# A change to a kernel

A Trainium2 kernel in raw Bass. Each change is traced through the code before it is run; then its result is given, and at the end why.

## The inputs

From the reference program:

~~~python
D_MODEL = 1024
BATCH = 1
SEQ = 2048
DEPTH = 1
DEC_BATCH = 1
DEC_SEQ = 64
PAST_LEN = 256
CHUNK = 64
N_META = 16
HEAD_DIM = 64
SWA_HEADS = 8
SWA_KV_HEADS = 2
SWA_GROUP = SWA_HEADS // SWA_KV_HEADS
WINDOW = 128
WINDOW_CHUNKS = WINDOW // CHUNK
DIFF_HEADS = 4
DIFF_V_DIM = 2 * HEAD_DIM
SWA_Q_W = SWA_HEADS * HEAD_DIM
SWA_KV_W = SWA_KV_HEADS * HEAD_DIM
DIFF_QK_W = DIFF_HEADS * 2 * HEAD_DIM
DIFF_V_W = DIFF_HEADS * DIFF_V_DIM
PROJ_W = SWA_Q_W + 2 * SWA_KV_W + 2 * DIFF_QK_W + DIFF_V_W
MIX_W = SWA_Q_W + DIFF_V_W
D_FF = -(-8 * D_MODEL // (3 * 256)) * 256
ROPE_THETA = 10000.0
NORM_EPS = 1e-6
Q_BLOCK = 128
ATTN_SCALE = HEAD_DIM ** -0.5
kernel_name = 'hymba_swa_sink_diff_attn_stream_step'
_drawn_inputs = setup_inputs
def setup_inputs(seed: int = 0) -> dict:
    key = jax.random.key(seed)
    ks = jax.random.split(key, 24)
    nrm = jax.random.normal
    f32 = jnp.float32
    swa_rows = min(WINDOW, PAST_LEN)
    return {
        'x_prompt': nrm(ks[0], (BATCH, SEQ, D_MODEL), f32),
        'x_sample': nrm(ks[1], (DEC_BATCH, DEC_SEQ, D_MODEL), f32),
        'cache_swa_k': nrm(ks[2], (DEPTH, DEC_BATCH, N_META + swa_rows, SWA_KV_HEADS, HEAD_DIM), f32),
        'cache_swa_v': nrm(ks[3], (DEPTH, DEC_BATCH, N_META + swa_rows, SWA_KV_HEADS, HEAD_DIM), f32),
        'cache_diff_k': nrm(ks[4], (DEPTH, DEC_BATCH, N_META + PAST_LEN, DIFF_HEADS, 2, HEAD_DIM), f32),
        'cache_diff_v': nrm(ks[5], (DEPTH, DEC_BATCH, N_META + PAST_LEN, DIFF_HEADS, DIFF_V_DIM), f32),
        'meta_tokens': nrm(ks[6], (N_META, D_MODEL), f32),
        'norm_mix_g': 1.0 + 0.02 * nrm(ks[7], (DEPTH, D_MODEL), f32),
        'w_in': nrm(ks[8], (DEPTH, D_MODEL, PROJ_W), f32) * D_MODEL ** -0.5,
        'attn_sinks': 0.5 * nrm(ks[9], (DEPTH, SWA_HEADS), f32),
        'lambda_q1': 0.1 * nrm(ks[10], (DEPTH, HEAD_DIM), f32),
        'lambda_k1': 0.1 * nrm(ks[11], (DEPTH, HEAD_DIM), f32),
        'lambda_q2': 0.1 * nrm(ks[12], (DEPTH, HEAD_DIM), f32),
        'lambda_k2': 0.1 * nrm(ks[13], (DEPTH, HEAD_DIM), f32),
        'subln_g': 1.0 + 0.02 * nrm(ks[14], (DEPTH, DIFF_V_DIM), f32),
        'w_out': nrm(ks[15], (DEPTH, MIX_W, D_MODEL), f32) * MIX_W ** -0.5,
        'norm_ffn_g': 1.0 + 0.02 * nrm(ks[16], (DEPTH, D_MODEL), f32),
        'w_gate': nrm(ks[17], (DEPTH, D_MODEL, D_FF), f32) * D_MODEL ** -0.5,
        'w_up': nrm(ks[18], (DEPTH, D_MODEL, D_FF), f32) * D_MODEL ** -0.5,
        'w_down': nrm(ks[19], (DEPTH, D_FF, D_MODEL), f32) * D_FF ** -0.5,
        'final_norm_g': 1.0 + 0.02 * nrm(ks[20], (D_MODEL,), f32),
    }
def setup_inputs(seed=0):
    import zlib
    import numpy as np
    out = dict(_drawn_inputs(seed))
    spreads = {}
    factors = {'attn_sinks': 26.12,
     'lambda_q1': 8.0,
     'subln_g': 5.259,
     'norm_ffn_g': 4.312,
     'final_norm_g': 8.667}
    for name, (base, spread) in spreads.items():
        noise = np.random.default_rng([zlib.crc32(name.encode()), seed]).standard_normal(out[name].shape)
        drawn = base * np.exp(spread * noise) if base else spread * noise
        out[name] = __import__('jax').numpy.asarray(drawn.astype(out[name].dtype))
    for name, factor in factors.items():
        out[name] = (out[name] * factor).astype(out[name].dtype)
    return out
~~~

## The kernel

This version passes the check below. Parts that the changes do not touch are left out, as marked.

~~~python
import math
from contextlib import ExitStack
import numpy as np
import concourse.bass as bass
from concourse import mybir
f32 = mybir.dt.float32
f16 = mybir.dt.float16
bf16 = mybir.dt.bfloat16
i32 = mybir.dt.int32
ACT = mybir.ActivationFunctionType
ALU = mybir.AluOpType
AX = mybir.AxisListType
RMAX = bass.bass_isa.ReduceOp.max
P = 128
D = 1024
KC = D // P
SEQ = 2048
META = 16
DEC = 64
# ... lines 20 to 23 left out
GRP = HS // KVS
HDIF = 4
HC = 2 * HDIF
VD = 2 * HD
# ... lines 28 to 31 left out
PROJ = 2304
NT = SEQ // P
TS = NT
NTT = NT + 1
# ... lines 36 to 40 left out
NKT = NT + 4
VW = VD + 1
# ... lines 43 to 45 left out
        self.nc, self.dram, self.ctx, self.sems = nc, dram, ctx, []
    def sb(self, name, shape, dt, ctx=None):
        return (ctx or self.ctx).enter_context(self.nc.sbuf_tensor(name, shape, dt))
# ... lines 49 to 51 left out
        self.sems.append(self.nc.alloc_semaphore(name=name))
# ... lines 53 to 64 left out
def pow2(nc, link, out, field, tmp_f, tmp_i, src_f, mult, add, lo=1.0, hi=254.0):
# ... lines 66 to 76 left out
 S_O, S_OA, S_OD, S_F7, S_NAI, S_EG) = range(34)
# ... lines 78 to 96 left out
        self.bank, self.before = {}, {}
# ... lines 98 to 113 left out
def phase_project(g, KV, WHL, K1, VH, VL):
    nc, dram = g.nc, g.dram
    with ExitStack() as ctx:
# ... lines 117 to 143 left out
        W32 = KV[:, 0:2 * KC * PROJ].bitcast(f32).rearrange("p (k n) -> p k n", k=KC)
# ... lines 145 to 166 left out
        at = (3 + NKT + 8) * HC * P + HC * (HD + 2)
# ... lines 168 to 173 left out
        SP = [g.ps(f"ws_ps{n}", [P, 512], f32, ctx) for n in range(2)]
# ... lines 175 to 177 left out
        col = lambda c: SC[:, c:c + 1]
# ... lines 179 to 192 left out
        s_ok, e_ok, pl_ok, av_ok, d_step, f_step, o_out = (
# ... lines 194 to 198 left out
        w_in = [s(f"w_chunk_in{k}") for k in range(KC)]
# ... lines 200 to 209 left out
        rows = lambda j: slice(tile_at(j) * P, (tile_at(j) + 1) * P)
        z_stores = lambda j: 16 * (0 if j < 0 else 8 + 2 * j + (2 if j == NT else 0))
        INIT = 17
        with nc.Block() as block:
# ... lines 214 to 369 left out
            def _(pool):
# ... lines 371 to 374 left out
                def rstd(j):
                    pool.wait_ge(stat_ok, j + 1)
                    nc.gpsimd.tensor_tensor(ST[:, 1:2], ST[:, 0:1], ST[:, 5:6], ALU.add).then_inc(pool_step, 1)
                    pool.wait_ge(pool_step, 2 * j + 1)
                    nc.gpsimd.tensor_tensor(ST[:, 2:3], ST[:, 1:2], ST[:, 4:5], ALU.pow).then_inc(pool_step, 1)
                    pool.wait_ge(pool_step, 2 * j + 2)
                    pool.wait_ge(lo_ok, j)
                    nc.gpsimd.tensor_tensor(ST[:, 3:4], ST[:, 2:3], ST[:, 6:7], ALU.mult).then_inc(rs_ok, 1)
# ... lines 383 to 704 left out
            def _(act):
# ... lines 706 to 811 left out
                def exps(j, u):
                    S = SP[u % 2][:, :].rearrange("p (h n) -> p h n", h=GRP)
# ... lines 814 to 1076 left out
                keep_busy(64)
LAG = 3
# ... lines 1079 to 1084 stand in the diff
META_LO = slice(META_ROWS - META, META_ROWS)
class Unit:
    def __init__(self, k, g, c, kind, blocks, rows, parts, cols, buf):
        self.k, self.g, self.c, self.kind, self.blocks, self.rows, self.parts, self.cols, self.buf = (
# ... lines 1089 to 1091 left out
        self.index, self.stage, self.n, self.h = index, stage, n, h
# ... lines 1093 to 1136 left out
        self.units, self.first, self.last = [], [], {}
# ... lines 1138 to 1177 left out
        self.at = [[] for _ in range(self.K)]
# ... lines 1179 to 1222 left out
        return self.first.index(k) if k in self.first[1:-1] else None
def phase_differential(g, WHL, K1, VH, VL):
    nc, dram = g.nc, g.dram
    plan = DiffPlan()
    units, groups, K = plan.units, plan.groups, plan.K
    with ExitStack() as ctx:
# ... lines 1229 to 1250 left out
        SP = [g.ps(f"ds_ps{n}", [P, 512], f32, ctx) for n in range(2)]
        OP = [g.ps(f"do_ps{c}", [P, 2, 512], f32, ctx) for c in range(2)]
        SC = g.SC
        col = lambda c: SC[:, c:c + 1]
# ... lines 1255 to 1265 left out
        n_stages = len(plan.stage_first) - 1
# ... lines 1267 to 1271 left out
        with nc.Block() as block:
            @block.sync
            def _(sp):
                def load_q1(stage):
                    gr = groups[4 * stage]
                    for q in range(gr.nq):
                        r = (gr.tile0 + q) * P
                        sp.dma_start(Q1[stage % 2][:, :, q * P:(q + 1) * P],
                                     g.q1[r:r + P, :].rearrange("p (h n) -> p h n", n=P)).then_inc(q_in[stage % 2], 16)
                def load_ql(stage):
                    gr = groups[4 * stage]
                    for q in range(gr.nq):
                        r = (gr.tile0 + q) * P
                        sp.dma_start(QL[stage % 2][:, q, :, 0:HD], g.ql[r:r + P, :].rearrange("p (h d) -> p h d", d=HD))\
                            .then_inc(ql_in[stage % 2], 16)
# ... lines 1287 to 1299 left out
                for stage in range(n_stages):
                    for h in range(HDIF):
                        if h == HDIF - 1 and stage + 2 < n_stages:
                            sp.wait_ge(s_ok, plan.stage_first[stage + 1])
                            load_q1(stage + 2)
                            sp.wait_ge(t2_ok, 4 * stage + 4)
                            if stage == 0:
# ... lines 1307 to 1312 stand in the diff
            @block.gpsimd
            def _(pool):
# ... lines 1315 to 1486 left out
            def _(pe):
# ... lines 1488 to 1508 left out
                def scores(u):
# ... lines 1510 to 1514 left out
                    if u.k in plan.stage_first:
                        stage = plan.stage_first.index(u.k)
# ... lines 1517 to 1532 left out
                def values(u):
# ... lines 1534 to 1537 left out
                    first = u.k == plan.first[gr.index] or u.k - 1 == plan.last[gr.index, 0]
# ... lines 1539 to 1583 left out
PAIRS = FF // (2 * P)
NORM_BEHIND = 2
ORDER = (0, 4, 1, 5, 2, 6, 3, 7, 16, 8, 12, 9, 13, 10, 14, 11, 15)
Q0 = 9
HALF = (4 * P, 4 * P + DEC // 2)
NC7 = 7 * KC // 2
A_HALF1 = 4 * P + DEC
STEPS = 14
(F_G, F_GI, F_ACT, F_CU, F_D, F_YI) = range(6)
# ... lines 1593 to 1598 left out
D_PAIRS = PAIRS - 1
# ... lines 1600 to 1602 left out
(X1, X2, X3, X4) = range(4)
def down_slots():
    def phase(first, second):
        for tp in (0, 2):
# ... lines 1607 to 1612 left out
SLOTS = down_slots()
# ... lines 1614 to 1621 left out
def norm_unit(q):
    if q < 8:
        return q // 2, q % 2
    return (4, 0) if q == 8 else (5 + (q - Q0) // 2, (q - Q0) % 2)
def turn_at(q, n):
    k = 2 * q + n - 5 if q < Q0 else 2 * (q - Q0) + n + 15
    if k < 0 or k == 15:
        return None
    return k // 4, k % 4
def turn_column(u):
    if u < 4:
        return u * P, P
    return (4 * P, DEC // 2) if u == 4 else ((u - 5) * P, P)
def phase_output_ffn(g, U, H, N):
    nc, dram = g.nc, g.dram
    with ExitStack() as ctx:
# ... lines 1638 to 1644 stand in the diff
        SH, SL = (at16(48128, D), at16(29696, D)), (at16(49152, D), at16(30720, D))
        mt = lambda at: [at16(at + 1024 * n, KC * P).rearrange("p (k n) -> p k n", k=KC) for n in range(2)]
        MT = ((mt(50176), mt(52224)), (mt(31744), mt(33792)))
        NF = (at32(23552, D), at32(25600, D))
# ... lines 1649 to 1667 left out
        def temp(n, k, w):
            if n < PAIRS:
                return at32(42240 + 1024 * k, w)
            if (n - PAIRS) % 2 == 0:
                return at32(29696 + 576 * k, w)
            return at32((46080 + 576 * k) if k < 9 else (36032 + 576 * (k - 9)), w)
        SI = lambda n, w: temp(n, 0, w)
        P1 = lambda n, x, w: temp(n, 1 + x, w)
        U2 = lambda n, x, w: temp(n, 3 + x, w)
        U3 = lambda n, x, w: temp(n, 5 + x, w)
        SUM = lambda n, k, w: temp(n, 7 + k, w)
        NV = [[N[:, h * NC7 * HALF[e]:(h + 1) * NC7 * HALF[e]].rearrange("p (c n) -> p c n", c=NC7) for h in range(2)]
              for e in range(2)]
        ST = g.sb("h_stats", [P, 8], f32, ctx)
        FS = g.sb("final_stats", [P, 3, NTT], f32, ctx)
        PS = g.sb("pair_scales", [P, PAIRS, 6], f32, ctx)
        GX = g.sb("gain_scale", [P, 2], f32, ctx)
        ML = g.sb("pair_max", [P, 4], f32, ctx)
        ME = g.sb("pair_max_all", [P, 4], f32, ctx)
        FE = g.sb("pair_fields", [P, 12], f32, ctx)
        FI = g.sb("pair_fields_int", [P, 6], i32, ctx)
        BK = [g.ps(f"bank{n}", [P, 512], f32, ctx) for n in range(8)]
        TM = [BK[4 + n][:, :].bitcast(f16) for n in range(2)]
# ... lines 1691 to 1693 left out
        col = lambda c: SC[:, c:c + 1]
        ps = lambda i, c: PS[:, i, c:c + 1]
        s = lambda n: g.sem("o_" + n)
        m_in, wo_hi, wo_lo, gb_in, wo_st, wo_back, rows_moved = (
            s(n) for n in ("mix_in", "w_out_hi", "w_out_lo", "gain_in", "w_out_stored", "w_out_back", "rows_moved"))
        x_in = [s(f"x_in{n}") for n in range(9)]
        w_in = [s(f"w_out_in{k}") for k in range(KC)]
# ... lines 1701 to 1708 left out
        (gu_max, gu_all, gu_sc, d_max, d_all, d_sc, ws_ok, gw_hi, gw_lo, d_hi, d_lo, y_ok, h_ok, step) = (
            s(n) for n in ("gu_max", "gu_max_all", "gu_scales", "down_max", "down_max_all", "down_scales", "weight_sums",
# ... lines 1711 to 1719 stand in the diff
        g_in, sq_ok, step_p, rs_ok, n_ok = (s(n) for n in ("gain_in", "squares", "pool_step", "rstd", "y_final"))
        stored = [s(f"stored{n}") for n in range(9)]
# ... lines 1722 to 1730 left out
        y_base = lambda e, i: 16 * i if e == 0 else 16 * PAIRS + 30 * i
# ... lines 1732 to 1746 left out
        def basis_region(tp, x):
            return hrow(8 + tp + (4 if x in (X3, X4) else 0))[:, half[1 if x in (X2, X4) else 0]]
        with nc.Block() as block:
            @block.sync
            def _(sp):
# ... lines 1752 to 1757 left out
                    sp.dma_start(M[og(q)], g.mix[t * P:(t + 1) * P, :]).then_inc(m_in, 16)
                def load_rows(q):
# ... lines 1760 to 1765 stand in the diff
                        sp.wait_ge(ws_ok, 4 * i - 1 + c)
                        sp.wait_ge(gw_lo, 7 * (i - 1) + (1, 6)[c])
# ... lines 1768 to 1775 left out
                def store_slot(i, j):
                    sp.wait_ge(gw_lo, 7 * i + j + 1)
                    sp.dma_start(g.gw[i, j], at16(SLOT_AT[j], 2048)).then_inc(gw_st[j], 16)
# ... lines 1779 to 1782 left out
                def slot_back(i, j):
# ... lines 1784 to 1790 left out
                    sp.dma_start(at16(SLOT_AT[j], 2048), g.gw[i, j]).then_inc(gw_back[j], 16)
                def down_back(i):
# ... lines 1793 to 1796 left out
                    else:
                        sp.wait_ge(y_ok, y_base(1, i - 1) + AFTER_B)
                    for h, V in enumerate((DH1, DL1)):
                        sp.dma_start(V, g.wd[i, h].rearrange("p (f n) -> p f n", f=2)).then_inc(d_back, 16)
                def quarter(i, n):
                    if n < 3:
                        sp.wait_ge(tl_ok, 4 * i)
# ... lines 1804 to 1806 left out
                    else:
                        sp.wait_ge(tl_ok, 4 * i + 1)
# ... lines 1809 to 1815 left out
                    else:
                        sp.dma_start(dram["y_sample"], hrow(t)[0:DEC, :]).then_inc(stored[hs(t)], 16)
# ... lines 1818 to 1824 stand in the diff
                        sp.dma_start(GB, g.gain_row.broadcast_to([P, D])).then_inc(gb_in, 16)
# ... lines 1826 to 1828 left out
                sp.wait_ge(wo_lo, KC)
# ... lines 1830 to 1841 left out
                sp.dma_start(GN, dram["final_norm_g"].broadcast_to([P, D])).then_inc(g_in, 16)
# ... lines 1843 to 1888 left out
                for i in range(1, PAIRS):
                    more, sums = i + 1 < PAIRS, i < D_PAIRS
# ... lines 1891 to 1904 left out
            def _(pool):
# ... lines 1906 to 1908 left out
                def rstd(q):
                    pool.wait_ge(sqo_ok, q + 1)
                    nc.gpsimd.tensor_tensor(ST[:, 1:2], ST[:, 0:1], ST[:, 5:6], ALU.add).then_inc(step_o, 1)
                    pool.wait_ge(step_o, 2 * q + 1)
                    nc.gpsimd.tensor_tensor(ST[:, 2:3], ST[:, 1:2], ST[:, 4:5], ALU.pow).then_inc(step_o, 1)
                    pool.wait_ge(step_o, 2 * q + 2)
                    pool.wait_ge(nf_ok, q)
                    nc.gpsimd.tensor_tensor(ST[:, 3:4], ST[:, 2:3], ST[:, 6:7], ALU.mult).then_inc(rso_ok, 1)
# ... lines 1917 to 1932 left out
                def max_gate_up(i):
                    pool.wait_ge(gu_max, i + 1)
                    nc.gpsimd.partition_all_reduce(ME[:, 0:2], ML[:, 0:2], P, RMAX).then_inc(gu_all, 1)
# ... lines 1936 to 1938 left out
                def weight_sums(i):
                    if i == 0:
                        pool.wait_ge(yo_ok, 2 * Q0)
                        pool.wait_ge(wo_st, 32)
# ... lines 1943 to 1948 stand in the diff
                    nc.gpsimd.tensor_tensor(XS[1], XS[3], quad(0, 0), ALU.subtract).then_inc(ws_ok, 1)
                    pool.wait_ge(ws_ok, 4 * i + 3)
                    nc.gpsimd.tensor_tensor(XS[2], quad(0, 1), XS[1], ALU.subtract).then_inc(ws_ok, 1)
                def down_sums(i, b):
                    if b:
                        pool.wait_ge(q_in[3], 16 * (i + 1))
                        pool.wait_ge(tw_ok, 4 * i + 3)
                        nc.gpsimd.tensor_tensor(TX, TZ, TX, ALU.subtract).then_inc(tw_ok, 1)
# ... lines 1957 to 1959 left out
                    nc.gpsimd.tensor_tensor(TY, TX, TY, ALU.subtract).then_inc(tw_ok, 1)
                    pool.wait_ge(tw_ok, 4 * i + 1)
# ... lines 1962 to 1967 stand in the diff
                    left, right, how = ((a21, a22, ALU.add), (a11, a21, ALU.subtract), (sums[0], a11, ALU.subtract),
                                        (sums[2], a12, ALU.subtract))[k]
                    if k == 0:
                        pool.wait_ge(mul_ok, 4 * n + 4)
                    if k > 1:
                        pool.wait_ge(s_ok, 4 * (n - PAIRS) + (None, None, 1, 3)[k])
                    nc.gpsimd.tensor_tensor(sums[k], left, right, how).then_inc(s_ok, 1)
                def row_factor(n):
                    pool.wait_ge(sq_ok, n + 1)
# ... lines 1977 to 1989 stand in the diff
                        max_gate_up(i + 1)
                    max_down(i)
                    if i < 2:
                        max_gate_up(i + 1)
# ... lines 1994 to 2003 left out
                for n in range(PAIRS, PAIRS + 2 * D_PAIRS):
                    i, b = (n - PAIRS) // 2, (n - PAIRS) % 2
# ... lines 2006 to 2011 stand in the diff
            def _(dve):
                link = Chain(dve, step)
                fe = lambda c: FE[:, c:c + 1]
                def mix_lo(q):
                    dve.wait_ge(mh_ok, q + 1)
                    if q:
                        dve.wait_ge(tm_ok, q)
                    m, hi, lo = M[og(q)], SH[og(q)], SL[og(q)]
                    nc.vector.scalar_tensor_tensor(lo[:, half[0]], m[:, half[0]], col(S_A), hi[:, half[0]], ALU.mult, ALU.subtract)
                    nc.vector.scalar_tensor_tensor(lo[:, half[1]], m[:, half[1]], DSC, hi[:, half[1]],
                                                   ALU.mult, ALU.subtract).then_inc(ml_ok, 1)
# ... lines 2023 to 2027 left out
                def residual(q, n):
# ... lines 2029 to 2033 left out
                    nc.vector.scalar_tensor_tensor(out, YO[n][0][:, :], col(S_OA), out, ALU.mult, ALU.add).then_inc(a_ok, 1)
                    dve.wait_ge(a_ok, 2 * q + n + 1)
                    nc.vector.scalar_tensor_tensor(out, YO[n][1][:, :], col(S_OD), out, ALU.mult, ALU.add).then_inc(ho_ok, 1)
                def norm_row(q):
                    u, m = norm_unit(q)
                    dve.wait_ge(rso_ok, q + 1)
                    if q == 8:
                        dve.wait_ge(d_lo, 2 * PAIRS)
                    if u:
                        dve.wait_ge(xh_ok, 4 * u - 2)
                        dve.wait_ge(t_ok, 4 * u)
                    if q == 0:
                        dve.wait_ge(gb_ok, 1)
                    nc.vector.scalar_tensor_tensor(NF[m], hrow(ORDER[q]), ST[:, 3:4], GB, ALU.mult, ALU.mult).then_inc(nf_ok, 1)
                def row_lo(u, m):
                    dve.wait_ge(xh_ok, 4 * u + m + 1)
                    e = 0 if u < 4 else 1
                    c, x = (slice(0, 1024), NF[0]) if m == 0 else (slice(1024, 1536), NF[1][:, half[1]])
                    if m > 1:
                        c, x = slice(1024 * m - 512, 1024 * m + 512), TC[e][:, 1024 * m - 2048:1024 * m - 1024]
                        dve.wait_ge(t_ok, 4 * u + 2 * m - 2)
                    if m == 1 and u == 4:
                        dve.wait_ge(rows_moved, 16)
                    if u:
                        dve.wait_ge(tn_ok, 4 * (u - 1) + m + 1)
                    nc.vector.tensor_tensor(NHL[e][1][:, c], x, NHL[e][0][:, c], ALU.subtract).then_inc(xl_ok, 1)
                def turned_lo(u, b):
                    dve.wait_ge(tn_ok, 4 * u + b + 1)
                    e = 0 if u < 4 else 1
                    c, w = turn_column(u)
                    k = slice(8 * b, min(8 * b + 8, NC7))
                    v = TN[1].rearrange("p (k n) -> p k n", k=KC)
                    nc.vector.tensor_copy(NV[e][1][:, k, c:c + w], v[:, 0:k.stop - k.start, 0:w]).then_inc(n_lo, 1)
                def max_gate_up(i, c):
                    dve.wait_ge(gu_in[c], 32 * (i + 1))
                    if c == 0 and i:
                        dve.wait_ge(gu_sc, i)
                    last = nc.vector.tensor_reduce(ML[:, c:c + 1], F[:, c, :, :, :].rearrange("p w k n -> p w (k n)"), AX.XY, ALU.max,
                                                   apply_absolute_value=True)
                    if c == 1:
                        last.then_inc(gu_max, 1)
# ... lines 2075 to 2093 left out
                def gate_up_scales(i):
                    dve.wait_ge(gu_all, i + 1)
# ... lines 2096 to 2103 stand in the diff
                    link(nc.vector.tensor_copy(FI[:, 0:4], FE[:, 0:4]))
                    nc.vector.tensor_scalar(PS[:, i, 0:4].bitcast(i32), FI[:, 0:4], 23, None, ALU.arith_shift_left).then_inc(gu_sc, 1)
                def down_scales(i):
# ... lines 2107 to 2114 left out
                    nc.vector.tensor_scalar(PS[:, i, 4:6].bitcast(i32), FI[:, 4:6], 23, None, ALU.arith_shift_left).then_inc(d_sc, 1)
                def slot_lo(i, j):
                    dve.wait_ge(gw_hi, 7 * i + j + 1)
                    nc.vector.scalar_tensor_tensor(slot(j, 1), S_OPS[j], ps(i, F_G), slot(j, 0), ALU.mult, ALU.subtract).then_inc(gw_lo, 1)
# ... lines 2119 to 2160 left out
                def sample_act_lo(i, n):
# ... lines 2162 to 2174 left out
                def change_basis(tp, x):
                    v, w = basis_region(tp, x), basis_region(tp, X4)
                    nc.vector.tensor_tensor(v, w, v, ALU.subtract).then_inc(cv_ok, 1)
                def add(e, i, y):
                    t = tiles(e)[y // 2]
                    rows = P if t < NT else DEC
                    dve.wait_ge(y_ok, y_base(e, i) + y + 1)
                    out = hrow(t)[0:rows, half[y % 2]]
                    nc.vector.scalar_tensor_tensor(out, BK[y_bank(e, y)][0:rows, :], PS[0:rows, i, F_YI:F_YI + 1], out,
                                                   ALU.mult, ALU.add).then_inc(h_ok, 1)
                def add_slot(i, n):
                    dve.wait_ge(y_ok, y_base(1, i) + n + 1)
                    if n or i:
                        dve.wait_ge(h_ok, y_base(1, i) + n - 1)
                    if SLOTS[n] is None:
                        rows, out = DEC, hrow(TS)[0:DEC, half[n - SAMPLE]]
                    else:
                        rows, out = P, basis_region(SLOTS[n][2], SLOTS[n][4])
                    nc.vector.scalar_tensor_tensor(out, BK[6 + n % 2][0:rows, :], PS[0:rows, i, F_YI:F_YI + 1], out,
                                                   ALU.mult, ALU.add).then_inc(h_ok, 1)
# ... lines 2195 to 2199 left out
                def out_weight_lo(k):
                    dve.wait_ge(wo_hi, k + 1)
                    nc.vector.scalar_tensor_tensor(WOL[0][:, k, :], W32[:, k, :], out_weight(k), WO[0][:, k, :],
# ... lines 2203 to 2226 stand in the diff
                    if both is not None:
                        row_lo(both, 3)
                mix_lo(0)
# ... lines 2230 to 2234 left out
                for q in range(Q0):
                    output_tile(q)
                    if q in (4, 5):
# ... lines 2238 to 2245 stand in the diff
                    if i == 0:
                        turned_lo(3, 1)
                        turned_lo(3, 2)
                        slot_lo(0, 2)
# ... lines 2250 to 2290 left out
                    if i == 1:
                        slot_lo(2, 0)
                    sum_3(0, i, 512, 1)
# ... lines 2294 to 2301 stand in the diff
                    if i == 0:
                        down_lo(0, 0)
# ... lines 2304 to 2310 left out
                    block_12(0, i, 512, 0)
                    act_lo(0, i, 0, i, 512, 2)
# ... lines 2313 to 2329 stand in the diff
                            max_gate_up(i + 2, max_at[y])
                        if not more and y == 11:
# ... lines 2332 to 2340 left out
                for i in range(PAIRS):
                    for b, (_, w) in enumerate(blocks(1)):
# ... lines 2343 to 2346 left out
                        def adds(*gs):
                            for s_ in gs if i else ():
                                if i == 1 and b == 0 and s_ == 0:
                                    dve.wait_ge(cv_ok, 8)
# ... lines 2351 to 2414 left out
                        if tail:
                            turned_lo(8, 3)
# ... lines 2417 to 2426 stand in the diff
                for n in range(NTT - NORM_BEHIND, NTT):
                    scale_row_tile(n)
            @block.scalar
            def _(act):
                def mix_hi(q):
                    act.wait_ge(m_in, 16 * (q + 1))
                    if q:
                        act.wait_ge(tm_ok, q)
                    if q == Q0:
                        act.wait_ge(gw_lo, 7 * PAIRS)
                    m, hi = M[og(q)], SH[og(q)]
                    nc.scalar.activation(hi[:, half[0]], m[:, half[0]], ACT.Copy, scale=col(S_A))
                    nc.scalar.activation(hi[:, half[1]], m[:, half[1]], ACT.Copy, scale=DSC).then_inc(mh_ok, 1)
# ... lines 2440 to 2450 left out
                def row_hi(u, m):
                    e = 0 if u < 4 else 1
                    if m < 2:
                        act.wait_ge(nf_ok, (2 * u if u < 5 else 2 * u - 1) + (0 if u == 4 else m) + 1)
                    else:
                        act.wait_ge(t_ok, 4 * u + 2 * m - 2)
                    if u == 4 and m == 0:
                        act.wait_ge(y_ok, 16 * PAIRS)
                    if u == 4 and m == 1:
                        act.wait_ge(rows_moved, 16)
                    if u:
                        act.wait_ge(tn_ok, 4 * (u - 1) + m + 1)
                    c, x = ((slice(0, 1024), NF[0]), (slice(1024, 1536), NF[1][:, half[1]]),
                            (slice(1536, 2560), TC[e][:, 0:1024]), (slice(2560, 3584), TC[e][:, 1024:2048]))[m]
                    nc.scalar.activation(NHL[e][0][:, c], x, ACT.Copy).then_inc(xh_ok, 1)
                def turned_hi(u, b):
                    act.wait_ge(tn_ok, 4 * u + b + 1)
                    if u == 0 and b == 0:
                        act.wait_ge(wo_lo, KC)
                    e = 0 if u < 4 else 1
                    c, w = turn_column(u)
                    k = slice(8 * b, min(8 * b + 8, NC7))
                    v = TN[0].rearrange("p (k n) -> p k n", k=KC)
                    nc.scalar.activation(NV[e][0][:, k, c:c + w], v[:, 0:k.stop - k.start, 0:w], ACT.Copy).then_inc(n_hi, 1)
                def slot_hi(i, j):
                    if j == 0:
                        act.wait_ge(gu_sc, i + 1)
                        for w in range(2):
                            act.wait_ge(gu_in[w], 32 * (i + 1))
                    if j > 1:
                        act.wait_ge(ws_ok, 4 * i + (None, None, 3, 1, 2, 4, 4)[j])
                    if i:
                        act.wait_ge(gu_ok, STEPS * (i - 1) + 2 * j + 2)
                        act.wait_ge(gw_st[j], 16 * i)
                    elif j > 1:
                        act.wait_ge(tn_ok, 16)
                    nc.scalar.activation(slot(j, 0), S_OPS[j], ACT.Copy, scale=ps(i, F_G)).then_inc(gw_hi, 1)
# ... lines 2488 to 2512 left out
                def silu(e, i, n, w, m):
# ... lines 2514 to 2521 left out
                    nc.scalar.activation(out, x, ACT.Silu, scale=ps(i, F_GI)).then_inc(si_ok, 1)
                def act_hi(e, i, b, n, w, m):
                    act.wait_ge(mul_ok, 4 * n + m + 1)
                    if e and i > 1 and b == 0 and m == 0:
                        act.wait_ge(y_ok, y_base(1, i - 1))
# ... lines 2527 to 2531 left out
                def sample_act_hi(i, n):
                    act.wait_ge(mul_ok, 4 * n + 4)
                    (a, z, hi, _), = a_parts(1, i, 1, 1, 0)
                    nc.scalar.activation(hi, U2(n, 0, 288)[:, a:z], ACT.Copy).then_inc(sah_ok, 1)
                def act_sum_hi(i, b, n, k):
                    act.wait_ge(s_ok, 4 * (n - PAIRS) + k + 1)
                    nc.scalar.activation(A1(i, 0, S_ORDER[k], 256 * b, 256), SUM(n, k, 256), ACT.Copy).then_inc(sh_ok, 1)
                def row_squares(n):
                    e = 0 if n < 8 else 1
                    act.wait_ge(h_ok, y_base(e, PAIRS - 1) + 2 * (n - 8 * e) + 2)
                    if n == 0:
                        act.wait_ge(gu_ok, STEPS * PAIRS)
                    else:
# ... lines 2545 to 2570 stand in the diff
                    if both is not None:
                        row_hi(both, 3)
                mix_hi(0)
                out_weight_hi(0)
                out_weight_hi(1)
                mixT_hi_out(0)
                for k in range(2, KC):
# ... lines 2578 to 2586 stand in the diff
                    copy_1(0, i, 512, 0)
                    copy_1(0, i, 512, 1)
# ... lines 2589 to 2598 stand in the diff
                            slot_hi(0, j)
                    steady = more and i > 1
                    if steady:
                        slot_hi(i + 1, 0)
# ... lines 2603 to 2687 left out
            def _(pe):
# ... lines 2689 to 2750 left out
                def gate_up(e, i, b, n, j, x):
# ... lines 2752 to 2762 left out
                    at, w = blocks(e)[b]
                    out = BK[PSUM_OF[j] + 3 * x][:, 0:w]
                    first = j in (0, 2, 3)
# ... lines 2766 to 2801 left out
                def down_slot(i, s_):
# ... lines 2803 to 2828 left out
                    o, w, tp, first, _ = SLOTS[s_]
# ... lines 2830 to 2850 left out
                def output_tile(q):
                    last_q = Q0 - 1 if q < Q0 else NTT - 1
# ... lines 2853 to 2902 left out
                for y in range(18):
                    if y in (0, 8):
                        pe.wait_ge(al_ok, act_count(block_no(1, D_PAIRS, 1), 3 if y else 2))
                    down(1, D_PAIRS, y)
def build(nc, dram):
    g = Prog(nc, dram, ExitStack())
    with g.ctx:
# ... lines 2910 to 2918 left out
        g.wo = nc.dram_tensor("w_out_halves_scratch", (2, P, KC * D), f16).ap()
        g.gw = nc.dram_tensor("gate_up_scratch", (PAIRS, 7, P, 2048), f16).ap()
        g.wd = nc.dram_tensor("down_scratch", (PAIRS, 2, P, 2 * D), f16).ap()
        g.GF, g.SO = g.sb("gain_ffn", [P, KC], f32), g.sb("gain_sub_scaled", [P, 1], f32)
        g.SG, g.MO = g.sb("gain_sub", [P, 1], f32), g.sb("w_out_max", [P, 8 * KC], f32)
        g.MA, g.ME = (g.sb(f"w_out_{n}", [P, 2], f32) for n in ("max_parts", "max_everywhere"))
# ... lines 2925 to 2930 stand in the diff
            g.q_in, g.ql_in = ([nc.alloc_semaphore(name=f"carry_{m}{n}") for n in range(2)] for m in ("q1_in", "ql_in"))
            g.k2_in = [nc.alloc_semaphore(name=f"carry_k2_in{n}") for n in range(3)]
            g.ao_stored = [nc.alloc_semaphore(name=f"carry_ao_stored{n}") for n in range(KVS)]
            g.kc_in, g.v_in = (nc.alloc_semaphore(name=f"carry_{m}") for m in ("cached_kT_in", "cached_v_in"))
            phase_project(g, KV, WHL, K1, VH, VL)
            g.phase_end()
            g.sems += g.q_in + g.ql_in + g.k2_in + g.ao_stored + [g.kc_in, g.v_in]
            phase_differential(g, WHL, K1, VH, VL)
        H = g.sb("residual_rows", [P, 9 * D], f32)
        N = g.sb("ffn_inT_sums", [P, 2 * NC7 * HALF[1]], f16)
        U = g.sb("tail_buffers", [P, 56576], f16)
        phase_output_ffn(g, U, H, N)
_OUT = [("y_prompt", (SEQ, D), (1, SEQ, D)), ("y_sample", (DEC, D), (1, DEC, D)),
        ("p_swa_k", (META + WIN, KVS * HD), (1, 1, META + WIN, KVS, HD)),
        ("p_swa_v", (META + WIN, KVS * HD), (1, 1, META + WIN, KVS, HD)),
        ("p_diff_k", (META + SEQ, HC * HD), (1, 1, META + SEQ, HDIF, 2, HD)),
        ("p_diff_v", (META + SEQ, HDIF * VD), (1, 1, META + SEQ, HDIF, VD)),
# ... lines 2948 to 2960 left out
def kernel(**inputs):
# ... lines 2962 to 2964 left out
    rows = [a["x_prompt"][0], a["x_sample"][0], a["meta_tokens"],
# ... lines 2966 to 2975 left out
    dram = {n: nc.dram_tensor(f"in_{n}", v.shape, mybir.dt.from_np(v.dtype), kind="ExternalInput").ap()
            for n, v in arrays.items()}
    for n, shape, _ in _OUT:
        dram[n] = nc.dram_tensor(f"out_{n}", shape, f32, kind="ExternalOutput").ap()
# ... lines 2980 to 2982 left out
~~~

## The check

Each version is built for the chip and then run in the instruction-level simulator with its race detector on. The run must end, and the outputs must be finite and agree with the reference within bounds. A version can fail by a data race, a semaphore race, a deadlock, NaN or inf, wrong values, a read of memory that it has not written, or a refusal by the build. The simulator fills memory that was never written with NaN and refuses most reads of bytes that still belong to an earlier tile.

## Change 1, to the kernel above

~~~diff
--- before.py
+++ after.py
@@ -1079,6 +1079,7 @@
 RING = 5
 NPIECE_SLOTS = 6
 AHEAD = 8
+EARLY = 6
 POOL_FULL = (0, 1, 2)
 META_COPIES = 5
 META_ROWS = META_COPIES * META
@@ -1307,6 +1308,11 @@
                                 for kv in range(KVS):
                                     sp.wait_ge(g.ao_stored[kv], 16 * NTT)
                             load_ql(stage + 2)
+                        if h == HDIF - 1 and stage + 1 == n_stages:
+                            sp.wait_ge(s_ok, plan.first[4 * stage + h])
+                            for k in range(EARLY):
+                                sp.dma_start(g.KV[:, 2 * k * D:2 * (k + 1) * D].bitcast(f32),
+                                             dram["w_out"][0, k * P:(k + 1) * P, :]).then_inc(g.w_early, 16)
                         store(groups[4 * stage + h])
                 for x in range(2):
                     sp.wait_ge(stored[x], 16 * len(groups) // 2)
@@ -1638,7 +1644,7 @@
         half = slice(0, D // 2), slice(D // 2, D)
         at16 = lambda at, n: U[:, at:at + n]
         at32 = lambda at, n: U[:, at:at + 2 * n].bitcast(f32)
-        W32 = N[:, 0:2 * KC * D].bitcast(f32).rearrange("p (k n) -> p k n", k=KC)
+        W32 = H[:, 0:KC * D].rearrange("p (k n) -> p k n", k=KC)
         wout = lambda at: at16(at, KC * D).rearrange("p (k n) -> p k n", k=KC)
         WO, WOL = (wout(29696), wout(15360)), (wout(37888), wout(4096))
         M = (at32(46080, D), at32(49408, D))
@@ -1711,9 +1717,9 @@
                            "gu_hi", "gu_lo", "down_hi", "down_lo", "y", "h", "dve_step"))
         gu_ok, cp_ok, u2_ok, u3_ok, c22_ok, c21_ok, c12_ok, si_ok, mul_ok, ah_ok, al_ok = (
             s(n) for n in ("products", "p1_copy", "u2", "u3", "c22", "c21", "c12", "silu", "act", "act_hi", "act_lo"))
-        tw_ok, th_ok, tl_ok, s_ok, sh_ok, sl_ok, sah_ok, sal_ok, cv_ok = (
+        tw_ok, th_ok, tl_ok, s_ok, sh_ok, sl_ok, sah_ok, sal_ok, cv_ok, cvp_ok = (
             s(n) for n in ("down_sums", "down_sum_hi", "down_sum_lo", "act_sums", "act_sum_hi", "act_sum_lo", "sample_act_hi",
-                           "sample_act_lo", "basis"))
+                           "sample_act_lo", "basis", "basis_back"))
         q_in = [s(f"down_quarter{n}") for n in range(4)]
         gw_st, gw_back = ([s(f"slot_{m}{n}") for n in range(7)] for m in ("stored", "back"))
         d_st, d_back = s("down_stored"), s("down_back")
@@ -1760,6 +1766,8 @@
                     t = ORDER[q]
                     if q >= Q0:
                         sp.wait_ge(stored[hs(t)], 16)
+                    elif t < KC:
+                        sp.wait_ge(wo_lo, t + 1)
                     sp.dma_start(hrow(t), dram["x"][t * P:(t + 1) * P, :]).then_inc(x_in[hs(t)], 16)
                 def load_gate_up(i, c):
                     if i:
@@ -1818,7 +1826,7 @@
                 for q in range(Q0):
                     load_mix(q)
                     if q == 0:
-                        for k in range(KC):
+                        for k in range(EARLY, KC):
                             sp.dma_start(W32[:, k, :], dram["w_out"][0, k * P:(k + 1) * P, :]).then_inc(w_in[k], 16)
                     load_rows(q)
                     if q == 0:
@@ -1943,6 +1951,8 @@
                     for w in range(2):
                         pool.wait_ge(gu_in[w], 32 * (i + 1))
                     pool.wait_ge(gw_lo, 7 * i)
+                    if i == 1:
+                        pool.wait_ge(gu_sc, 2)
                     nc.gpsimd.tensor_tensor(XS[3], quad(1, 0), quad(1, 1), ALU.add).then_inc(ws_ok, 1)
                     nc.gpsimd.tensor_tensor(XS[0], quad(0, 0), quad(1, 0), ALU.subtract).then_inc(ws_ok, 1)
                     pool.wait_ge(ws_ok, 4 * i + 2)
@@ -1962,6 +1972,9 @@
                     nc.gpsimd.tensor_tensor(TX, TZ, TX, ALU.subtract).then_inc(tw_ok, 1)
                     pool.wait_ge(tw_ok, 4 * i + 2)
                     nc.gpsimd.tensor_tensor(TZ, TZ, TY, ALU.subtract).then_inc(tw_ok, 1)
+                def change_basis_back(tp, x):
+                    v, w = basis_region(tp, x), basis_region(tp, X4)
+                    nc.gpsimd.tensor_tensor(v, w, v, ALU.subtract).then_inc(cvp_ok, 1)
                 def act_sum(n, k):
                     a11, a12, a22, a21 = (v[:, 0:256] for v in (SI(n, 256), P1(n, 0, 256), U3(n, 0, 256), U2(n, 0, 256)))
                     sums = [SUM(n, j, 256) for j in range(4)]
@@ -1977,13 +1990,14 @@
                     nc.gpsimd.tensor_tensor(FS[:, 1, n:n + 1], FS[:, 0, n:n + 1], ST[:, 5:6], ALU.add).then_inc(step_p, 1)
                     pool.wait_ge(step_p, n + 1)
                     nc.gpsimd.tensor_tensor(FS[:, 2, n:n + 1], FS[:, 1, n:n + 1], ST[:, 4:5], ALU.pow).then_inc(rs_ok, 1)
-                for q in range(Q0):
+                for q in range(Q0 - 1):
                     rstd(q)
                     if q % 2:
                         token_sums(q // 2)
                     if q == 6:
                         max_gate_up(0)
                 weight_sums(0)
+                rstd(Q0 - 1)
                 for i in range(PAIRS):
                     more = i + 1 < PAIRS
                     if i > 1 and more:
@@ -2006,6 +2020,11 @@
                     for k in range(4):
                         act_sum(n, k)
                     down_sums(i, b)
+                pool.wait_ge(h_ok, y_base(1, D_PAIRS))
+                for tp in range(1, 4):
+                    change_basis_back(tp, X2)
+                for tp in range(4):
+                    change_basis_back(tp, X3)
                 for n in range(8, NTT):
                     row_factor(n)
             @block.vector
@@ -2096,8 +2115,7 @@
                     top_exponent(fe(6), 0)
                     link(nc.vector.tensor_tensor(fe(6), fe(6), col(S_EG), ALU.add))
                     clamped(fe(F_GI), fe(6), 1.0, -146.0)
-                    link(nc.vector.tensor_tensor(fe(9), col(S_EG), fe(F_GI), ALU.subtract))
-                    link(nc.vector.tensor_scalar(fe(F_G), fe(9), 120.0, None, ALU.add))
+                    link(nc.vector.scalar_tensor_tensor(fe(F_G), col(S_EG), 120.0, fe(F_GI), ALU.add, ALU.subtract))
                     clamped(fe(F_ACT), fe(6), -2.0, 624.0)
                     link(nc.vector.tensor_tensor(fe(7), fe(F_GI), fe(F_ACT), ALU.add))
                     clamped(fe(F_CU), fe(7), 1.0, -127.0)
@@ -2203,24 +2221,33 @@
                                                    ALU.mult, ALU.subtract).then_inc(wo_lo, 1)
                 def output_tile(q):
                     last_q = Q0 - 1 if q < Q0 else NTT - 1
-                    if q < last_q:
+                    if q in (0, Q0):
                         mix_lo(q + 1)
                     if q == Q0:
                         row_lo(4, 0)
                         row_lo(4, 1)
+                    elif q == Q0 - 1:
+                        norm_row(q - 1)
+                        slot_lo(0, 0)
+                        turned_lo(*turn_at(q, 0))
+                        row_lo(*norm_unit(q - 1))
                     elif q:
                         norm_row(q - 1)
                         row_lo(*norm_unit(q - 1))
                     residual(q, 0)
+                    if q == Q0 - 1:
+                        slot_lo(0, 1)
                     if q < last_q:
                         mixT_lo_out(q + 1)
-                    if turn_at(q, 0):
+                    if turn_at(q, 0) and q != Q0 - 1:
                         turned_lo(*turn_at(q, 0))
                     both = 4 if q == Q0 else norm_unit(q - 1)[0] if q and norm_unit(q - 1)[1] else None
                     if both is not None:
                         row_lo(both, 2)
                     if q == Q0 - 1:
                         turned_lo(3, 0)
+                    if q + 2 <= last_q:
+                        mix_lo(q + 2)
                     residual(q, 1)
                     if turn_at(q, 1) and q != Q0 - 1:
                         turned_lo(*turn_at(q, 1))
@@ -2238,8 +2265,6 @@
                         max_gate_up(0, q - 4)
                     if q == 7:
                         gate_up_scales(0)
-                        for j in range(2):
-                            slot_lo(0, j)
                 dve.wait_ge(wo_st, 32)
                 for i in range(PAIRS):
                     more = i + 1 < PAIRS
@@ -2294,8 +2319,6 @@
                     block_22(0, i, 512, 1)
                     if steady:
                         slot_lo(i + 1, 3)
-                    if i == 0:
-                        max_gate_up(1, 1)
                     product_act(0, i, i, 512, 1)
                     block_21(0, i, 512, 0)
                     act_lo(0, i, 0, i, 512, 1)
@@ -2313,17 +2336,19 @@
                     if i and more:
                         slot_lo(i + 1, 5 if steady else 2)
                     if i == 0:
-                        gate_up_scales(1)
+                        max_gate_up(1, 1)
                     block_12(0, i, 512, 1)
                     product_act(0, i, i, 512, 3)
                     act_lo(0, i, 0, i, 512, 3)
                     if not more:
                         norm_row(Q0 - 1)
                         mix_lo(Q0)
-                    slots_at = {1: 0, 3: 1, 6: 2, 9: 3, 12: 4} if i == 0 else {1: 3, 3: 4, 5: 5, 7: 6} if i == 1 else {1: 6}
+                    slots_at = {4: 0, 6: 1, 8: 2, 10: 3, 12: 4} if i == 0 else {1: 3, 3: 4, 5: 5, 7: 6} if i == 1 else {1: 6}
                     max_at = {10: 0, 13: 1} if i else {}
                     for y in range(16):
                         add(0, i, y)
+                        if i == 0 and y == 1:
+                            gate_up_scales(1)
                         if more and y in slots_at:
                             slot_lo(i + 1, slots_at[y])
                         if i + 2 < PAIRS and y in max_at:
@@ -2417,10 +2442,11 @@
                 act_lo(1, D_PAIRS, 1, block_no(1, D_PAIRS, 1), 288, 3)
                 dve.wait_ge(h_ok, y_base(1, D_PAIRS))
                 for y in range(18):
-                    if y < 16 and y % 2 == 0:
-                        change_basis(y // 2 % 4, X2 if y < 8 else X3)
-                    if y < 16:
-                        dve.wait_ge(cv_ok, 8 + y // 2 + 1)
+                    if y == 0:
+                        change_basis(0, X2)
+                        dve.wait_ge(cv_ok, 9)
+                    elif y < 16 and y % 2 == 0:
+                        dve.wait_ge(cvp_ok, y // 2)
                     add(1, D_PAIRS, y)
                     if y % 2 and y // 2 >= NORM_BEHIND:
                         scale_row_tile(8 + y // 2 - NORM_BEHIND)
@@ -2545,26 +2571,36 @@
                         act.wait_ge(sq_ok, n)
                     nc.scalar.activation(SQJ[1], hrow(n), ACT.Square, scale=D ** -0.5, accum_out=FS[:, 0, n:n + 1]).then_inc(sq_ok, 1)
                 def out_weight_hi(k):
-                    act.wait_ge(w_in[k], 16)
+                    if k < EARLY:
+                        act.wait_ge(g.w_early, 16 * EARLY)
+                    else:
+                        act.wait_ge(w_in[k], 16)
                     nc.scalar.activation(WO[0][:, k, :], W32[:, k, :], ACT.Copy, scale=out_weight(k)).then_inc(wo_hi, 1)
                 def output_tile(q):
                     last_q = Q0 - 1 if q < Q0 else NTT - 1
-                    if q < last_q:
+                    if q in (0, Q0):
                         mix_hi(q + 1)
                     if q == Q0:
                         row_hi(4, 0)
                         row_hi(4, 1)
+                    elif q == Q0 - 1:
+                        slot_hi(0, 0)
+                        row_hi(*norm_unit(q - 1))
+                        turned_hi(*turn_at(q, 0))
+                        slot_hi(0, 1)
                     elif q:
                         row_hi(*norm_unit(q - 1))
                     if q < last_q:
                         mixT_hi_out(q + 1)
-                    if turn_at(q, 0):
+                    if turn_at(q, 0) and q != Q0 - 1:
                         turned_hi(*turn_at(q, 0))
                     both = 4 if q == Q0 else norm_unit(q - 1)[0] if q and norm_unit(q - 1)[1] else None
                     if both is not None:
                         row_hi(both, 2)
                     if q == Q0 - 1:
                         turned_hi(3, 0)
+                    if q + 2 <= last_q:
+                        mix_hi(q + 2)
                     squares_out(q)
                     if turn_at(q, 1) and q != Q0 - 1:
                         turned_hi(*turn_at(q, 1))
@@ -2578,9 +2614,6 @@
                     out_weight_hi(k)
                 for q in range(Q0):
                     output_tile(q)
-                    if q == 7:
-                        for j in range(2):
-                            slot_hi(0, j)
                 act.wait_ge(wo_st, 32)
                 for i in range(PAIRS):
                     more = i + 1 < PAIRS
@@ -2589,10 +2622,11 @@
                     if i == 0:
                         turned_hi(3, 1)
                         turned_hi(3, 2)
+                    if i == 0:
+                        slot_hi(0, 2)
                     silu(0, i, i, 512, 0)
                     if i == 0:
                         turned_hi(3, 3)
-                        slot_hi(0, 2)
                     act_hi(0, i, 0, i, 512, 0)
                     if i == 0:
                         for j in range(3, 7):
@@ -2925,6 +2959,7 @@
         with ExitStack() as att:
             nk, nv = HC * NTT * P, NKT * HDIF * VW
             KV = g.sb("keys_values", [P, nk + 2 * nv], f16, att)
+            g.KV, g.w_early = KV, nc.alloc_semaphore(name="carry_w_out_early")
             K1 = KV[:, 0:nk].rearrange("p (h n) -> p h n", h=HC)
             VH, VL = KV[:, nk:nk + nv], KV[:, nk + nv:nk + 2 * nv]
             WHL = g.sb("w_in_hi_lo", [P, 2 * KC * PROJ], f16, att)
~~~

### Trace

1. The hunks, in order.
- `EARLY = 6`.
- Differential SP: six `w_out` DMAs into `g.KV` columns 0..12287 (f16), each incrementing `g.w_early`.
- `W32` moves from `N` to `H[:, 0:KC * D]`.
- New semaphore `cvp_ok`.
- `load_rows` waits `wo_lo >= t + 1` for `t < KC`.
- Output-phase `W32` loads cover only k = 6, 7.
- `weight_sums(1)` waits `gu_sc >= 2`.
- New Pool function `change_basis_back`.
- `rstd(8)` moves behind `weight_sums(0)`.
- Seven Pool `change_basis_back` calls behind `h_ok`.
- Two DVE ops on `FE` are fused into one `scalar_tensor_tensor`.
- DVE `output_tile`: `mix_lo` runs two tiles ahead, and `slot_lo(0, 0..1)` moves into q = 8.
- `max_gate_up(1, 1)` and `gate_up_scales(1)` move later, and `slots_at` changes.
- The last DVE loop waits on `cvp_ok`.
- ACT `out_weight_hi` waits `g.w_early >= 96` for k < 6, and ACT `output_tile` mirrors the DVE changes.
- `slot_hi(0, 2)` moves ahead of `silu`.
- `build` sets `g.KV` and allocates `carry_w_out_early`.

2. Early DMAs. Does the overwrite of `KV` race with readers of `K1`?
- `nk = HC * NTT * P` = 8·17·128 = 17408, so head-half h owns columns 2176h..2176h+2175.
- The DMAs cover 6·2048 = 12288 columns, which reaches into h = 5 and stops short of 13056, where h = 6 starts.
- Halves 6 and 7 belong to differential head 3, the last group.
- The wait `s_ok >= plan.first[4 * stage + h]` has the same form as `plan.stage_first[stage + 1]`, a count of score units. It reads as "all units before head 3's group are done".
- Source and destination are both f32 [128, 1024], so there is no cast on the SP queue.
- On the printed lines this wait closes the race. The increments of `s_ok` are left out.

3. Who writes the bytes that `out_weight_hi(k)` reads?
- The read is `W32[:, k, :]`, now `H[:, 1024k:1024(k+1)]`.
- `H = g.sb("residual_rows", [P, 9 * D], f32)` is allocated after `phase_differential`, at the indentation outside `with ExitStack() as att`. `KV` has been released by then.
- For k = 6, 7 the loop `range(EARLY, KC)` writes through `H`, and `w_in[k]` orders the read.
- For k = 0..5 the only writer of the weights is the DMA into `g.KV`, which is the tensor `keys_values`.
- `KV` is the first allocation inside `att`, and `H` is the first one after it. The byte offsets match: 2k·1024·2 = k·1024·4 = 4096k. The change relies on the two tensors sharing an address.

4. Does any write through `H` reach those bytes first?
- The first other writer of `H` is `load_rows`, through `hrow(t)`.
- For t = `ORDER[0]` = 0 it now waits `wo_lo >= 1`.
- That needs `out_weight_lo(0)`, which waits `wo_hi >= 1`, which `out_weight_hi(0)` increments.
- So `H[:, 0:1024]` is written under the name `residual_rows` only after its first read.
- The ACT order is `mix_hi(0)`, then `out_weight_hi(0)`. This is the second printed ACT step of the phase.
- If the addresses coincide, the bytes were last written as `keys_values`, and the simulator refuses a read of bytes that still belong to an earlier tile.
- If they do not coincide, the bytes belong to another released tensor or were never written, and this is still a read of memory not written as `H`.
- `act.wait_ge(g.w_early, 96)` orders the read in time but does not change which tensor wrote the bytes. The fault follows on every schedule.

5. `g.w_early` is incremented by 6·16 = 96, and the wait is for the full 96. The Trainium skill, DMA: Bandwidth & Descriptors, says only the full count means the data landed. With these six DMAs in flight on a shared semaphore a partial wait is unsafe, but this one is the total. The semaphore is not added to `g.sems`, like the other carry semaphores during their first phase. No printed clear touches it between the increments and the wait.

6. Can the new `load_rows` wait deadlock?
- SP issues `load_mix(0)`, then `W32` 6 and 7, and only then blocks on `wo_lo >= 1`.
- ACT needs `m_in >= 16` and `w_early`, both issued already.
- For q = 1, `load_mix(1)` comes before the wait `wo_lo >= 5` (t = 4). For q = 7, t = 7 waits for 8.
- The `GB` load now sits behind `wo_lo >= 1`.
- The DVE prologue after `mix_lo(0)` is left out, so a dependence of `out_weight_lo` on `gb_in` cannot be settled.
- `hrow(7)` overwrites `W32[:, 7]` after `wo_lo >= 8`, which follows `wo_hi >= 8`. Both readers are done by then.

7. `mix` two tiles ahead.
- In ACT `output_tile(0)`: `mix_hi(1)` waits `tm_ok >= 1`, then `mixT_hi_out(1)` runs, then `mix_hi(2)` waits `m_in >= 48` and `tm_ok >= 2`.
- `tm_ok >= 2` is the transpose of tile 1, which `mixT_hi_out(1)` should already need.
- `m_in >= 48` needs `load_mix(2)`, which is behind `load_rows(1)` and `wo_lo >= 5`.
- ACT issues all `out_weight_hi` before `output_tile(0)`, so ACT does not block that.
- The counts are mixes 0, 1, 2..8 in the first run and 9, 10, 11..16 in the second, 17 in all, in rising order. The values of `mh_ok` and `ml_ok` are unchanged.
- The waits inside `load_mix` are left out.

8. Pool reordering around q = 8.
- `weight_sums(0)` waits `yo_ok >= 18` and `wo_st >= 32` before `rstd(8)`.
- `rso_ok >= 9` is needed first by `norm_row(8)`, which runs in the last pair.
- DVE q = 8 runs `norm_row(7)` (`rstd(7)` is before the block), then `slot_lo(0, 0)`, which waits `gw_hi >= 1`.
- ACT `slot_hi(0, 0)` needs `gu_sc >= 1`, which DVE raises at q = 7.
- `row_hi(3, 1)` needs `nf_ok >= 8`, which `norm_row(7)` gives.
- `turned_*(2, 3)` needs `tn_ok >= 12` only. No cycle appears in these lines.

9. `gate_up_scales(1)` now comes after `add(0, 0, 1)`.
- It needs `gu_all >= 2`, from Pool `max_gate_up(1)` after `gu_max >= 2`. DVE raises that earlier in the same trip.
- `weight_sums(1)` waits `gu_sc >= 2`. Its position on Pool is left out.
- The fused op computes (EG + 120) − GI, which equals (EG − GI) + 120 for these small integers. Both inputs start at partition 0 and the op stays inside `link`.

10. Basis change on Pool.
- `cvp_ok` counts 1..3 for X2 with tp 1..3, and 4..7 for X3 with tp 0..3.
- DVE at even y waits for `y // 2`: y = 2 needs 1 (tp 1, X2), y = 8 needs 4 (tp 0, X3), and y = 14 needs 7.
- X4 of tp is tile 12 + tp, second half, written at y = 9 + 2tp.
- Its Pool readers are counts tp (X2) and 4 + tp (X3), both covered by the wait at y = 8 + 2tp.
- The operands are SBUF only, so GpSimd's lack of PSUM access does not matter here.
- The Pool wait on `h_ok` has the same value as the DVE wait. Whether `row_factor` for n < 8 stands before it on Pool is left out.

11. Weighing. Steps 2 and 5 to 10 show no certain fault in the printed lines. They leave only possible cycles or races that depend on omitted waits, and most of those lie later in the output phase. Step 4 is certain by the printed lines. At the start of the output phase, `out_weight_hi(0)` reads `H[:, 0:1024]`, which no instruction has written as `residual_rows`. The forecast is a refused read of another tile's bytes, ahead of any later fault. A residual chance remains that the ownership check lets the aliasing through.

Verdict before the run: it reads memory that it has not written, or goes out of bounds (chance of passing: 17 in 100).

### Result

The version read memory that it had not written, or went out of bounds.

~~~text
RuntimeError: Attempt to read data for sbuf tensor residual_rows (id: 121) accessed memory that's potentially conflicting with
  - keys_values (line 48, 
~~~

## Why change 1 failed

Another version passed the same check. Against the failing version (the hunks that bear on the fault; 2 others are left out):

~~~diff
--- before.py
+++ after.py
@@ -2956,9 +2956,9 @@
         g.GF, g.SO = g.sb("gain_ffn", [P, KC], f32), g.sb("gain_sub_scaled", [P, 1], f32)
         g.SG, g.MO = g.sb("gain_sub", [P, 1], f32), g.sb("w_out_max", [P, 8 * KC], f32)
         g.MA, g.ME = (g.sb(f"w_out_{n}", [P, 2], f32) for n in ("max_parts", "max_everywhere"))
+        nk, nv = HC * NTT * P, NKT * HDIF * VW
+        KV = g.sb("keys_values", [P, nk + 2 * nv], f16)
         with ExitStack() as att:
-            nk, nv = HC * NTT * P, NKT * HDIF * VW
-            KV = g.sb("keys_values", [P, nk + 2 * nv], f16, att)
             g.KV, g.w_early = KV, nc.alloc_semaphore(name="carry_w_out_early")
             K1 = KV[:, 0:nk].rearrange("p (h n) -> p h n", h=HC)
             VH, VL = KV[:, nk:nk + nv], KV[:, nk + nv:nk + 2 * nv]
@@ -2971,10 +2971,12 @@
             g.phase_end()
             g.sems += g.q_in + g.ql_in + g.k2_in + g.ao_stored + [g.kc_in, g.v_in]
             phase_differential(g, WHL, K1, VH, VL)
-        H = g.sb("residual_rows", [P, 9 * D], f32)
-        N = g.sb("ffn_inT_sums", [P, 2 * NC7 * HALF[1]], f16)
-        U = g.sb("tail_buffers", [P, 56576], f16)
-        phase_output_ffn(g, U, H, N)
+        rows, sums = 18 * D, NC7 * HALF[1]
+        H = KV[:, 0:rows].bitcast(f32)
+        N = (KV[:, rows:rows + sums], g.sb("ffn_inT_sums_lo", [P, sums], f16))
+        S = KV[:, rows + sums:]
+        U = g.sb("tail_buffers", [P, 56576 - 4 * D], f16)
+        phase_output_ffn(g, U, H, N, S)
 _OUT = [("y_prompt", (SEQ, D), (1, SEQ, D)), ("y_sample", (DEC, D), (1, DEC, D)),
         ("p_swa_k", (META + WIN, KVS * HD), (1, 1, META + WIN, KVS, HD)),
         ("p_swa_v", (META + WIN, KVS * HD), (1, 1, META + WIN, KVS, HD)),
~~~

The message names the pair: a read of `residual_rows` meets bytes that belong to `keys_values`. In the differential phase SP loads six `w_out` chunks into `g.KV[:, 2 * k * D:2 * (k + 1) * D]`. `KV` is released when `with ExitStack() as att` ends, and `H = g.sb("residual_rows", ...)` is allocated over it. `W32` is now a view of `H`, and the output phase loads only `range(EARLY, KC)`, k = 6, 7. So `W32[:, k, :]` for k = 0..5 (24576 bytes per partition) is read with no write as `H`. The reader is likely `out_weight_hi(0)`, since the message names no instruction.

The deciding rule is the one given under The check, and the message reports a case of it: a read of bytes that still belong to an earlier tile is refused. The wait on `g.w_early` does not change which tensor wrote the bytes. In the original kernel, `range(KC)` wrote all eight chunks through `W32` itself.

The repair allocates `KV` outside `att` and sets `H = KV[:, 0:rows].bitcast(f32)`. Writer and reader then share one tensor and the same offset, 4096k bytes. This is a cure, because the alias now holds by construction.

On a chip the weights would be right only if both tensors start at the same address. The message shows overlap but not equal starts (not run).

The trace in hindsight. Steps 3 and 4 decided it: chunks 0..5 were written only as `keys_values`, and `load_rows` cannot write `hrow(0)` before `wo_lo >= 1`. 

The result settles step 11's doubt, "A residual chance remains that the ownership check lets the aliasing through": the check refuses it. It also confirms the overlap that step 4 left open, though not equal start addresses.

Step 2 rested on the left-out `s_ok` increments. Step 4 rested on the left-out definition of `hrow`. Steps 6, 7, 9 and 10 rested on omitted waits and positions. The listed hunks leave those lines alone. The trace named no second fault.

To carry over. When a load moves into an earlier phase, check that it writes through the same SBUF tensor that the later phase reads, and that this tensor stays allocated across both phases. A full semaphore wait orders the read but does not make a released tensor's bytes readable under a new name.
